# A change to a kernel

A Trainium2 kernel in Tile for eight cores. Each change is traced through the code before it is run; then its result is given, and at the end why.

## The inputs

From the reference program:

~~~python
D_MODEL = 1024
BATCH = 1
SEQ = 512
DEPTH = 1
D_CONV = 1024
CONV_K = 31
D_RNN = 1280
LRU_HEADS = 16
LRU_BLOCK = D_RNN // LRU_HEADS
LRU_CONV_K = 4
LRU_C = 8.0
D_FF = ((int(math.ceil(8 * D_MODEL / 3)) + 255) // 256) * 256
IN_SPLITS = (2 * D_CONV, D_RNN, D_RNN, D_MODEL, D_MODEL)
D_IN = sum(IN_SPLITS)
EPS = 1e-6
kernel_name = "hybrid_conformer_conv_rglru_gated_block"
_drawn_inputs = setup_float32
def setup_float32(seed: int = 0) -> dict:
    key = jax.random.key(0)
    ks = jax.random.split(key, 32)
    f32 = jnp.float32
    L = DEPTH
    def nrm(k, shape, fan_in, scale=1.0):
        return jax.random.normal(k, shape, f32) * (scale * fan_in ** -0.5)
    def small(k, shape, s=0.02):
        return jax.random.normal(k, shape, f32) * s
    x = jax.random.normal(ks[0], (BATCH, SEQ, D_MODEL), f32)
    a0 = jax.random.uniform(ks[16], (L, D_RNN), f32, 0.9, 0.999)
    lru_lambda = jnp.log(a0) - jnp.log1p(-a0)
    return {
        "x": x,
        "norm1_g": 1.0 + small(ks[1], (L, D_MODEL)),
        "w_in": nrm(ks[2], (L, D_MODEL, D_IN), D_MODEL),
        "b_in": small(ks[3], (L, D_IN)),
        "conv_dw_w": nrm(ks[4], (L, CONV_K, D_CONV), CONV_K),
        "conv_dw_b": small(ks[5], (L, D_CONV)),
        "conv_ln_g": 1.0 + small(ks[6], (L, D_CONV)),
        "conv_ln_b": small(ks[7], (L, D_CONV)),
        "conv_w_out": nrm(ks[8], (L, D_CONV, D_MODEL), D_CONV),
        "conv_b_out": small(ks[9], (L, D_MODEL)),
        "lru_conv_w": nrm(ks[10], (L, LRU_CONV_K, D_RNN), LRU_CONV_K),
        "lru_conv_b": small(ks[11], (L, D_RNN)),
        "lru_wa": nrm(ks[12], (L, LRU_HEADS, LRU_BLOCK, LRU_BLOCK), LRU_BLOCK),
        "lru_ba": small(ks[13], (L, D_RNN)),
        "lru_wx": nrm(ks[14], (L, LRU_HEADS, LRU_BLOCK, LRU_BLOCK), LRU_BLOCK),
        "lru_bx": small(ks[15], (L, D_RNN)),
        "lru_lambda": lru_lambda,
        "lru_w_out": nrm(ks[17], (L, D_RNN, D_MODEL), D_RNN),
        "w_mix_out": nrm(ks[18], (L, D_MODEL, D_MODEL), D_MODEL),
        "norm2_g": 1.0 + small(ks[19], (L, D_MODEL)),
        "ffn_w1": nrm(ks[20], (L, D_MODEL, D_FF), D_MODEL),
        "ffn_w3": nrm(ks[21], (L, D_MODEL, D_FF), D_MODEL),
        "ffn_w2": nrm(ks[22], (L, D_FF, D_MODEL), D_FF),
        "norm_f_g": 1.0 + small(ks[23], (D_MODEL,)),
    }
def setup_float32(seed=0):
    import zlib
    import numpy as np
    out = dict(_drawn_inputs(seed))
    spreads = {}
    factors = {'norm1_g': 5.179,
     'b_in': 2.971,
     'conv_dw_b': 16.362,
     'conv_ln_g': 40.078,
     'conv_ln_b': 42.212,
     'conv_b_out': 30.379,
     'lru_conv_b': 11.073,
     'lru_ba': 41.321,
     'lru_bx': 35.742,
     'norm2_g': 16.303,
     'norm_f_g': 24.489}
    for name, (base, spread) in spreads.items():
        noise = np.random.default_rng([zlib.crc32(name.encode()), seed]).standard_normal(out[name].shape)
        drawn = base * np.exp(spread * noise) if base else spread * noise
        out[name] = __import__('jax').numpy.asarray(drawn.astype(out[name].dtype))
    for name, factor in factors.items():
        out[name] = (out[name] * factor).astype(out[name].dtype)
    return out
def setup_inputs():
    return {k: jnp.asarray(v).astype(jnp.bfloat16) for k, v in setup_float32(0).items()}
~~~

## The kernel

This version passes the check below.

~~~python
from concourse import bass, mybir
from concourse.masks import make_identity
AF = mybir.ActivationFunctionType
ALU = mybir.AluOpType
E = mybir.EngineType
BF = mybir.dt.bfloat16
F32 = mybir.dt.float32
EIGHT = ("core_a", "core_b", "hbm")
GROUPS = [list(range(8))]
EPS = 1e-6
def input_shard_spec():
    return {
        "conv_dw_w": (None, None, EIGHT),
        "conv_dw_b": (None, EIGHT),
        "lru_conv_w": (None, None, EIGHT),
        "lru_conv_b": (None, EIGHT),
        "lru_wa": (None, EIGHT, None, None),
        "lru_wx": (None, EIGHT, None, None),
        "lru_ba": (None, EIGHT),
        "lru_bx": (None, EIGHT),
        "lru_lambda": (None, EIGHT),
        "ffn_w1": (None, None, EIGHT),
        "ffn_w3": (None, None, EIGHT),
        "ffn_w2": (None, EIGHT, None),
    }
def bc(ap, dim, n):
    a = ap.unsqueeze(dim)
    shape = list(a.shape)
    shape[dim] = n
    return a.broadcast_to(shape)
def kernel(tc, ins, outs):
    nc = tc.nc
    out = outs[0]
    from contextlib import ExitStack
    with ExitStack() as es:
        es.enter_context(nc.allow_low_precision("bf16 activations"))
        es.enter_context(nc.allow_non_contiguous_dma("weight slices"))
        es.enter_context(tc.manual_schedule(engines={E.PE, E.Activation, E.DVE, E.Pool, E.SP}))
        P = es.enter_context(tc.sbuf_pool(name="sb", bufs=1))
        PS = es.enter_context(tc.psum_pool(name="ps", bufs=8))
        reuse = dict(hs="junk0", gel0="junk1", gel1="thg", snd_h0="s8a", snd_h1="s8b",
                     xc="x0", xg="a_sb", xn="T0", un="T1", mb="hT4", squ="u2", sqx="hT6",
                     s1_0="x0", s1_1="x1", s1_2="x2", s3_0="hT0", s3_1="hT1", s3_2="hT2", sl_0="hT3", sl_1="hT4",
                     sl_2="s8a", fT0="a_sb", fT1="u2", fT2="s8b", snd_f0="T0", snd_f1="T1", snd_f2="A0", snd_f3="A1",
                     snd_o0="hT5", snd_o1="hT6", snd_o2="hT0", snd_o3="hT1", jo0="A20", jo1="A21", jo2="hT2", jo3="hT3", th00="x0", th01="x1", th10="x2", th11="x3", tha="y0",
                     snd_g="y1", mw2="hold", mw4="junk0", mw6="y0", w1_1="ma1",  IX0="th00", IX1="th10", mult0="y0m", mult1="y1m", w1_0="w_gab")
        def sb(shape, dt, name):
            return P.tile(shape, dt, name=name, tag=reuse.get(name, name))
        def ps(shape=(128, 512), dt=F32):
            return PS.tile(list(shape), dt, name="ps", tag="ps")
        def mm(o, l, r, start, stop, **kw):
            nc.tensor.matmul(o, lhsT=l, rhs=r, start=start, stop=stop, skip_group_check=True, **kw)
        rcv_g = sb([128, 8, 2, 64], BF, "rcv_g")
        rcv_h = sb([128, 8, 64], BF, "rcv_h")
        rcv_t = sb([128, 2, 64], BF, "rcv_t")
        rcv_u = sb([128, 8, 64], BF, "rcv_u")
        rcv_x = [sb([128, 8, 2, 64], BF, f"rcv_x{i}") for i in range(4)]
        rcv_r = sb([128, 8, 64], F32, "rcv_r")
        NJ = 4
        rcv_f = [sb([128, 1024], BF, f"rcv_f{j}") for j in range(NJ)]
        rcv_o = [sb([128, 1024], BF, f"rcv_o{j}") for j in range(NJ)]
        shared = [rcv_g, rcv_h, rcv_t, rcv_u, *rcv_x, rcv_r, *rcv_f, *rcv_o]
        cc = es.enter_context(
            tc.collective(replica_groups=GROUPS, shared_outs=[t[:] for t in shared], sems=len(shared))
        )
        nsem = [0]
        def a2a(dst, src):
            s = cc.sems[nsem[0]]
            nsem[0] += 1
            inc = cc.remote_dma_broadcast_einops(dst, src, remote_sem=s, rearrange="R p S f -> S p R f")
            cc.wait_inc(s, inc, acquire=[dst])
        def ag(dst, src):
            s = cc.sems[nsem[0]]
            nsem[0] += 1
            inc = cc.remote_dma_broadcast_einops(dst, src, remote_sem=s, repeat="R p f -> S p R f")
            cc.wait_inc(s, inc, acquire=[dst])
        wz = sb([128, 512], BF, "wz")
        nc.vector.memset(wz[:], 0.0)
        pw = ps()
        for i in range(9):
            mm(pw[:], wz[:, 0:128], wz[:], True, True)
        r1 = sb([8, 128], BF, "r1")
        rA = sb([14, 80], BF, "rA")
        rB = sb([6, 80], BF, "rB")
        rC = sb([34, 128], BF, "rC")
        rD = sb([26, 128], BF, "rD")
        x_sb = [sb([128, 1024], BF, f"x{i}") for i in range(4)]
        for i in range(4):
            (nc.sync if i % 2 == 0 else nc.scalar).dma_start(out=x_sb[i][:], in_=ins["x"][0, i * 128:(i + 1) * 128, :])
            if i == 0:
                nc.sync.dma_start(out=r1[:], in_=ins["norm1_g"][0].rearrange("(k p) -> k p", p=128))
        pid = nc.sync.partition_id()
        b_in = ins["b_in"]
        epst = sb([128, 1], F32, "epst")
        nc.gpsimd.memset(epst[:], EPS)
        hold = sb([128, 1], F32, "hold")
        nc.gpsimd.memset(hold[:], 0.0)
        ident = sb([128, 128], BF, "ident")
        make_identity(nc, ident[:])
        U = sb([128, 4, 540], BF, "U")
        nc.gpsimd.memset(U[:, :, 0:32], 0.0)
        zp = [sb([80, 515], BF, f"zp{h}") for h in range(2)]
        for h in range(2):
            nc.gpsimd.memset(zp[h][:, 0:3], 0.0)
        W4 = sb([128, 4, 8], F32, "W4")
        nc.gpsimd.memset(W4[:], 0.0)
        for o, n in ((4, "lru_lambda"), (0, "lru_ba"), (2, "lru_bx")):
            nc.gpsimd.dma_start(out=rB[o:o + 2, :], in_=ins[n][0].rearrange("(h p) -> h p", p=80))
        wab = [sb([80, 2, 80], BF, n) for n in ("lwa", "lwx")]
        w_in = ins["w_in"][0].rearrange("(k p) c -> p k c", p=128)
        def win(off, per, name, pieces):
            t = sb([128, 8, per], BF, name)
            n = 8 // pieces
            for i in range(pieces):
                nc.sync.dma_start(out=t[:, i * n:(i + 1) * n, :],
                                  in_=w_in[:, i * n:(i + 1) * n, bass.ds(pid * per + off, per)])
            return t
        w_rx = win(2048, 160, "w_rx", 2)
        for j, c in ((0, 2048), (2, 3328)):
            nc.sync.dma_start(out=rA[j:j + 2, :],
                              in_=b_in[0, bass.ds(pid * 160 + c, 160)].rearrange("(h p) -> h p", p=80))
        w_a = win(0, 128, "w_a", 2)
        for j, c in ((32, 0), (33, 1024)):
            nc.sync.dma_start(out=rC[j:j + 1, :], in_=b_in[:, bass.ds(pid * 128 + c, 128)])
        w_g = win(1024, 128, "w_g", 2)
        w_rg = win(3328, 160, "w_rg", 2)
        nc.sync.dma_start(out=rD[0:2, :], in_=b_in[0, bass.ds(pid * 256 + 4608, 256)].rearrange("(b p) -> b p", p=128))
        w_gab = win(4608, 256, "w_gab", 2)
        x_own = sb([64, 1024], BF, "x_own")
        nc.sync.dma_start(out=x_own[:], in_=ins["x"][0, bass.ds(pid * 64, 64), :])
        lw = sb([128, 10, 1024], BF, "lw")
        lwv = ins["lru_w_out"][0].rearrange("(r p) c -> p r c", p=160)
        for i in range(4):
            nc.sync.dma_start(out=lw[:, 2 * i:2 * i + 2, :], in_=lwv[0:128, 2 * i:2 * i + 2, :])
        lwt = ins["lru_w_out"][0].rearrange("(r p) c -> r p c", p=160)
        for i in range(2):
            nc.sync.dma_start(out=lw[:, 8 + i, :], in_=lwt[:, 128 + 16 * i:144 + 16 * i, :])
        bout = sb([1, 1024], BF, "bout")
        nc.sync.dma_start(out=bout[:], in_=ins["conv_b_out"][:, :])
        cw = sb([128, 8, 1024], BF, "cw")
        cwv = ins["conv_w_out"][0].rearrange("(k p) c -> p k c", p=128)
        for i in range(4):
            nc.sync.dma_start(out=cw[:, i * 2:(i + 1) * 2, :], in_=cwv[:, i * 2:(i + 1) * 2, :])
        mwv = ins["w_mix_out"][0].rearrange("(k p) c -> p k c", p=128)
        mwk = [None] * 8
        def load_mix(k, n):
            t = sb([128, n, 1024], BF, f"mw{k}")
            nc.sync.dma_start(out=t[:], in_=mwv[:, k:k + n, :])
            for i in range(n):
                mwk[k + i] = t[:, i, :]
        warm = sb([128, 1], F32, "warm")
        nc.scalar.activation(out=warm[:], in_=epst[:], func=AF.Sqrt)
        ones = sb([128, 128], BF, "ones")
        nc.vector.memset(ones[:], 1.0)
        quad = sb([128, 128], F32, "quad")
        sdel = sb([128, 32], BF, "sdel")
        nc.vector.tensor_tensor(out=sdel[:], in0=ident[:, 0:32], in1=ident[:, 32:64], op=ALU.add)
        for j in (2, 3):
            nc.vector.tensor_tensor(out=sdel[:], in0=sdel[:], in1=ident[:, j * 32:(j + 1) * 32], op=ALU.add)
        sel = sb([128, 32], BF, "sel")
        nc.vector.memset(sel[:, 16:32], 0.0)
        nc.vector.tensor_tensor(out=sel[:, 0:16], in0=sdel[:, 0:16], in1=sdel[:, 16:32], op=ALU.add)
        for q in range(4):
            nc.vector.tensor_copy(out=quad[:, q * 32:(q + 1) * 32], in_=sdel[:])
        def turn(rows, n, w, name):
            t = ps((w, n), BF)
            nc.tensor.transpose(t[:], rows[:], ident[:n, :n])
            c = sb([w, n], F32, name)
            nc.vector.tensor_copy(out=c[:], in_=t[:])
            return c
        ss = [sb([128, 1], F32, f"ss{i}") for i in range(4)]
        rs = [sb([128, 1], F32, f"rs{i}") for i in range(4)]
        dg = [sb([128, 128], BF, f"dg{i}") for i in range(4)]
        junk = [sb([128, 1024], BF, f"junk{i}") for i in range(2)]
        def sq_act(i):
            nc.scalar.activation(out=junk[0][:], in_=x_sb[i][:], func=AF.Square, accum_out=ss[i][:])
        def sq_dve(i):
            nc.vector.scalar_tensor_tensor(out=junk[1][:], in0=x_sb[i][:], scalar=1.0, in1=x_sb[i][:],
                                           op0=ALU.mult, op1=ALU.mult, accum_out=ss[i][:])
        def rsq(i):
            nc.scalar.activation(out=ss[i][:], in_=ss[i][:], func=AF.Sqrt, scale=1.0 / 1024, bias=epst[:])
        def dgs(i):
            nc.vector.reciprocal(out=rs[i][:], in_=ss[i][:])
            nc.vector.tensor_scalar(out=dg[i][:], in0=ident[:], scalar1=rs[i][:], scalar2=None, op0=ALU.mult)
        hTp = [sb([128, 2, 512], BF, f"hT{2 * i}") for i in range(4)]
        hT = [hTp[k // 2][:, k % 2, :] for k in range(8)]
        def turn_x(half):
            tk = [ps() for _ in range(4)]
            for i in range(2):
                for k in range(8):
                    c = k % 2 * 256 + i * 128
                    mm(tk[k // 2][:, c:c + 128], x_sb[half * 2 + i][:, k * 128:(k + 1) * 128],
                       dg[half * 2 + i][:], i == 0 and k % 2 == 0, True)
            return tk
        def evac_x(half, i, tk, ks=(0, 1)):
            o = hTp[i][:, :, half * 256:half * 256 + 256]
            t = tk[i][:].rearrange("p (k t) -> p k t", k=2)
            if i % 2 == 0:
                for k in ks:
                    nc.scalar.activation(out=o[:, k, :], in_=t[:, k, :], func=AF.Copy, scale=g1[:, 2 * i + k:2 * i + k + 1])
            else:
                nc.vector.tensor_tensor(out=o, in0=t, in1=bc(g1[:, 2 * i:2 * i + 2], 2, 256), op=ALU.mult)
        def proj(w, c0, m, t=None, ks=range(8), ts=slice(0, 512)):
            t = ps() if t is None else t
            for k in ks:
                mm(t[:m, 0:ts.stop - ts.start], w[:, k, c0:c0 + m], hT[k][:, ts], k == 0, k == 7)
            return t
        tr1 = ps((128, 8), BF)
        nc.tensor.transpose(tr1[:], r1[:], ident[:8, :8])
        sq_act(0)
        rsq(0)
        sq_dve(1)
        rsq(1)
        dgs(0)
        nc.gpsimd.dma_start(out=rA[4:12, :], in_=ins["lru_conv_w"][0].rearrange("k (h p) -> (k h) p", p=80))
        sq_act(2)
        g1 = sb([128, 8], F32, "g1")
        nc.vector.tensor_copy(out=g1[:], in_=tr1[:])
        dgs(1)
        nc.gpsimd.dma_start(out=rA[12:14, :], in_=ins["lru_conv_b"][0].rearrange("(h p) -> h p", p=80))
        tkA = turn_x(0)
        rsq(2)
        sq_dve(3)
        evac_x(0, 0, tkA, (0,))
        rsq(3)
        evac_x(0, 0, tkA, (1,))
        dgs(2)
        dgs(3)
        nc.gpsimd.dma_start(out=rC[0:31, :], in_=ins["conv_dw_w"][0])
        nc.gpsimd.dma_start(out=rC[31:32, :], in_=ins["conv_dw_b"][:, :])
        for t, n in zip(wab, ("lru_wa", "lru_wx")):
            nc.gpsimd.dma_start(out=t[:], in_=ins[n][0].rearrange("h i j -> i h j"))
        for i in range(1, 4):
            evac_x(0, i, tkA)
        tkB = turn_x(1)
        for i in range(4):
            evac_x(1, i, tkB)
        cA = turn(rA, 14, 80, "cA")
        d4 = sb([80, 8, 80], BF, "d4")
        nc.gpsimd.tensor_tensor(out=d4[:], in0=bc(ident[:80, :80], 1, 8), in1=bc(cA[:, 4:12], 2, 80), op=ALU.mult)
        for o, n in ((2, "conv_ln_g"), (10, "conv_ln_b"), (18, "norm2_g")):
            nc.gpsimd.dma_start(out=rD[o:o + 8, :], in_=ins[n][0].rearrange("(k p) -> k p", p=128))
        half = (slice(0, 256), slice(256, 512))
        trx = [[ps(), ps()], None]
        for k in range(8):
            for h in range(2):
                proj(w_rx, h * 80, 80, trx[0][h], (k,), half[0])
        cB = turn(rB, 6, 80, "cB")
        trx[1] = [ps(), ps()]
        for k in range(8):
            for h in range(2):
                proj(w_rx, h * 80, 80, trx[1][h], (k,), half[1])
        hb = sb([80, 4], F32, "hb")
        nc.vector.tensor_scalar(out=hb[:], in0=cB[:, 0:4], scalar1=0.5, scalar2=None, op0=ALU.mult)
        sp4 = sb([80, 2], F32, "sp4")
        nc.scalar.activation(out=sp4[:], in_=cB[:, 4:6], func=AF.Softplus, scale=-1.0)
        nc.scalar.activation(out=warm[:], in_=epst[:], func=AF.Tanh)
        xb = [sb([80, 512], BF, f"xb{h}") for h in range(2)]
        for h in range(2):
            nc.vector.tensor_scalar(out=zp[h][:, 3:259], in0=trx[0][h][:80, 0:256],
                                    scalar1=cA[:, h:h + 1], scalar2=None, op0=ALU.add)
        nc.scalar.activation(out=zp[0][:, 259:515], in_=trx[1][0][:80, 0:256], func=AF.Identity, bias=cA[:, 0:1])
        nc.vector.tensor_scalar(out=zp[1][:, 259:515], in0=trx[1][1][:80, 0:256], scalar1=cA[:, 1:2], scalar2=None,
                                op0=ALU.add)
        ta = proj(w_a, 0, 128)
        cC = turn(rC, 34, 128, "cC")
        a_sb = sb([128, 512], BF, "a_sb")
        nc.scalar.activation(out=a_sb[:], in_=ta[:], func=AF.Identity, bias=cC[:, 32:33])
        nc.vector.tensor_scalar(out=sp4[:], in0=sp4[:], scalar1=4.0, scalar2=None, op0=ALU.mult)
        hbg = sb([128, 1], F32, "hbg")
        nc.vector.tensor_scalar(out=hbg[:], in0=cC[:, 33:34], scalar1=0.5, scalar2=None, op0=ALU.mult)
        for q in range(2):
            for h in range(2):
                t = ps()
                for k in range(4):
                    mm(t[:80, 0:256], d4[:, 2 * k + h, :], zp[h][:, k + q * 256:k + q * 256 + 256], k == 0, k == 3)
                nc.vector.tensor_scalar(out=xb[h][:, q * 256:q * 256 + 256], in0=t[:80, 0:256],
                                        scalar1=cA[:, 12 + h:13 + h], scalar2=None, op0=ALU.add)
        for g in range(4):
            for j in range(4):
                n = 8 if j < 3 else 7
                src = cC[32 * g:32 * (g + 1), (2 - j) % 4:31:4]
                nc.gpsimd.tensor_scalar(out=W4[32 * j:32 * (j + 1), g, 8 - n:8], in0=src[:, 0:n],
                                        scalar1=0.5, scalar2=None, op0=ALU.mult)
        cL = sb([128, 4, 8, 32], BF, "cL")
        nc.gpsimd.tensor_tensor(
            out=cL[:].rearrange("p g i c -> p (g i) c"),
            in0=bc(sdel[:], 1, 32),
            in1=bc(W4[:].rearrange("p g i -> p (g i)"), 2, 32),
            op=ALU.mult,
        )
        th = [[sb([80, 512], F32, f"th{h}{gi}") for gi in range(2)] for h in range(2)]
        y = [sb([80, 512], F32, f"y{h}") for h in range(2)]
        T = [sb([80, 512], F32, f"T{h}") for h in range(2)]
        A = [sb([80, 512], F32, f"A{h}") for h in range(2)]
        A2 = [sb([80, 512], F32, f"A2{h}") for h in range(2)]
        V = T
        IX = [sb([80, 512], BF, f"IX{h}") for h in range(2)]
        def gates(h):
            for gi in range(2):
                t = ps()
                mm(t[:80, :], wab[gi][:, h, :], xb[h][:], True, True)
                nc.scalar.activation(out=th[h][gi][:], in_=t[:80, :], func=AF.Tanh, scale=0.5,
                                     bias=hb[:, 2 * gi + h:2 * gi + h + 1])
        def decay(h):
            nc.scalar.activation(out=T[h][:], in_=y[h][:], func=AF.Tanh)
            nc.scalar.activation(out=A2[h][:], in_=y[h][:], func=AF.Exp, scale=-2.0)
            nc.scalar.activation(out=A[h][:], in_=y[h][:], func=AF.Exp, scale=-1.0)
        def y_of(h):
            nc.vector.tensor_scalar(out=y[h][:], in0=th[h][0][:], scalar1=1.0, scalar2=sp4[:, h:h + 1], op0=ALU.add,
                                    op1=ALU.mult)
        def ix_of(h):
            nc.vector.scalar_tensor_tensor(out=IX[h][:], in0=th[h][1][:], scalar=1.0, in1=xb[h][:], op0=ALU.add,
                                           op1=ALU.mult)
        def v_of(h):
            nc.vector.scalar_tensor_tensor(out=V[h][:], in0=A2[h][:], scalar=1.0, in1=T[h][:], op0=ALU.add,
                                           op1=ALU.mult)
        tg = proj(w_g, 0, 128, None, range(0, 4))
        gates(0)
        gates(1)
        y_of(0)
        ix_of(0)
        y_of(1)
        proj(w_g, 0, 128, tg, range(4, 8))
        thg = sb([128, 512], BF, "thg")
        nc.scalar.activation(out=thg[:], in_=tg[:], func=AF.Tanh, scale=0.5, bias=hbg[:])
        u2 = sb([128, 512], BF, "u2")
        nc.vector.scalar_tensor_tensor(out=u2[:], in0=thg[:], scalar=1.0, in1=a_sb[:], op0=ALU.add, op1=ALU.mult)
        decay(0)
        decay(1)
        trg = [proj(w_rg, 0, 80), proj(w_rg, 80, 80)]
        for g in range(4):
            for j in range(4):
                o = U[32 * j:32 * (j + 1), g, 28 + j:540]
                i_ = u2[32 * g:32 * (g + 1), 0:512 - j]
                (nc.gpsimd if j == 3 else nc.vector).tensor_copy(out=o, in_=i_)
        ix_of(1)
        mu_ = [sb([80, 512], BF, f"mult{h}") for h in range(2)]
        hs = sb([80, 2, 512], BF, "hs")
        for h in range(2):
            v_of(h)
            nc.scalar.activation(out=mu_[h][:], in_=V[h][:], func=AF.Sqrt, scale=0.25)
        for h in range(2):
            nc.vector.tensor_tensor(out=IX[h][:], in0=IX[h][:], in1=mu_[h][:], op=ALU.mult)
            nc.vector.tensor_tensor_scan(out=hs[:, h, :], data0=A[h][:], data1=IX[h][:], initial=0.0,
                                         op0=ALU.mult, op1=ALU.add)
        cD = turn(rD, 26, 128, "cD")
        hbd = sb([128, 2], F32, "hbd")
        nc.vector.tensor_scalar(out=hbd[:], in0=cD[:, 0:2], scalar1=0.5, scalar2=None, op0=ALU.mult)
        tcv = ps()
        for i in range(8):
            for g in range(4):
                mm(tcv[32 * g:32 * (g + 1), :], cL[:, g, i, :], U[:, g, 4 * i:4 * i + 512], i == 0, i == 7,
                   tile_position=(0, 32 * g))
        snd_u = sb([128, 512], BF, "snd_u")
        nc.scalar.activation(out=snd_u[:], in_=tcv[:], func=AF.Identity, bias=cC[:, 31:32])
        a2a(rcv_u[:], snd_u[:].rearrange("p (s t) -> p s t", s=8))
        nc.scalar.copy(out=warm[:], in_=hold[:])
        load_mix(0, 2)
        load_mix(2, 2)
        squ = sb([128, 8, 64], BF, "squ")
        nc.gpsimd.tensor_tensor(out=squ[:], in0=rcv_u[:], in1=rcv_u[:], op=ALU.mult)
        for h in range(2):
            gel = sb([80, 512], BF, f"gel{h}")
            nc.scalar.activation(out=gel[:], in_=trg[h][:80, :], func=AF.Gelu_apprx_tanh, bias=cA[:, 2 + h:3 + h])
            snd_h = sb([80, 512], BF, f"snd_h{h}")
            nc.vector.tensor_tensor(out=snd_h[:], in0=hs[:, h, :], in1=gel[:], op=ALU.mult)
            sv = snd_h[:].rearrange("p (s t) -> p s t", s=8)
            if h == 0:
                a2a(rcv_h[0:80], sv)
            else:
                s = cc.sems[nsem[0]]
                nsem[0] += 1
                inc = cc.remote_dma_broadcast_einops(rcv_h[80:128], sv[0:48], remote_sem=s,
                                                     rearrange="R p S f -> S p R f")
                for i in range(2):
                    inc += cc.remote_dma_broadcast_einops(rcv_t[:, i, :], sv[48 + 16 * i:64 + 16 * i], remote_sem=s,
                                                          rearrange="R p S f -> S (R p) f")
                cc.wait_inc(s, inc, acquire=[rcv_h[80:128], rcv_t[:]])
        load_mix(4, 2)
        f2 = lambda t: t[:].rearrange("p s h t -> p s (h t)")
        snd_g = sb([128, 8, 2, 64], BF, "snd_g")
        tha = sb([128, 2, 512], BF, "tha")
        def gate_mm(gi, t=None):
            t = proj(w_gab, gi * 128, 128) if t is None else t
            nc.scalar.activation(out=tha[:, gi, :], in_=t[:], func=AF.Tanh, scale=0.5, bias=hbd[:, gi:gi + 1])
        def gate_fin(gi):
            nc.vector.tensor_scalar(out=snd_g[:, :, gi, :], in0=tha[:, gi, :].rearrange("p (s t) -> p s t", s=8),
                                    scalar1=0.5, scalar2=0.5, op0=ALU.mult, op1=ALU.add)
        gate_mm(0)
        gate_fin(0)
        gate = rcv_g[:].rearrange("p r b t -> p (r b) t")
        tgb = proj(w_gab, 128, 128, None, range(0, 2))
        ps_mu = ps()
        for r in range(8):
            mm(ps_mu[:, 0:64], ones[:], rcv_u[:, r, :], r == 0, r == 7)
        proj(w_gab, 128, 128, tgb, range(2, 4))
        ps_sq = ps()
        for r in range(8):
            mm(ps_sq[:, 0:64], ones[:], squ[:, r, :], r == 0, r == 7)
        proj(w_gab, 128, 128, tgb, range(4, 8))
        ps_b = ps()
        def lru_out():
            for r in range(10):
                rhs = rcv_h[:, r, :] if r < 8 else rcv_t[:, r - 8, :]
                for c in range(8):
                    mm(ps_b[:, c * 64:(c + 1) * 64], lw[:, r, c * 128:(c + 1) * 128], rhs, r == 0 and c == 0, r == 9)
        mu = sb([128, 64], F32, "mu")
        nc.vector.tensor_scalar(out=mu[:], in0=ps_mu[:, 0:64], scalar1=1.0 / 1024, scalar2=None, op0=ALU.mult)
        var = sb([128, 64], F32, "var")
        mu2 = sb([128, 64], F32, "mu2")
        nc.vector.tensor_tensor(out=mu2[:], in0=mu[:], in1=mu[:], op=ALU.mult)
        xc = sb([128, 8, 64], BF, "xc")
        nc.vector.tensor_tensor(out=xc[:], in0=rcv_u[:], in1=bc(mu[:], 1, 8), op=ALU.subtract)
        nc.vector.scalar_tensor_tensor(out=var[:], in0=ps_sq[:, 0:64], scalar=1.0 / 1024, in1=mu2[:], op0=ALU.mult,
                                       op1=ALU.subtract)
        nc.vector.tensor_scalar(out=var[:], in0=var[:], scalar1=0.0, scalar2=EPS, op0=ALU.max, op1=ALU.add)
        nc.scalar.activation(out=var[:], in_=var[:], func=AF.Sqrt)
        nc.scalar.activation(out=warm[:], in_=epst[:], func=AF.Silu)
        rv = sb([128, 64], F32, "rv")
        nc.vector.reciprocal(out=rv[:], in_=var[:])
        xg = sb([128, 8, 64], BF, "xg")
        nc.vector.tensor_tensor(out=xg[:], in0=xc[:], in1=bc(cD[:, 2:10], 2, 64), op=ALU.mult)
        gate_mm(1, tgb)
        xn = sb([128, 8, 64], BF, "xn")
        un = sb([128, 8, 64], BF, "un")
        for q in range(2):
            k4 = slice(4 * q, 4 * q + 4)
            nc.vector.tensor_tensor(out=xn[:, k4, :], in0=xg[:, k4, :], in1=bc(rv[:], 1, 4), op=ALU.mult)
            if q == 0:
                gate_fin(1)
                a2a(f2(rcv_g), f2(snd_g))
            nc.vector.tensor_tensor(out=xn[:, k4, :], in0=xn[:, k4, :], in1=bc(cD[:, 10 + 4 * q:14 + 4 * q], 2, 64),
                                    op=ALU.add)
            nc.scalar.activation(out=un[:, k4, :], in_=xn[:, k4, :], func=AF.Silu)
        FT = ((0, 128), (128, 128), (256, 96))
        w1k, w3k = [], []
        def load_up(i, which):
            lst, n, nm = ((w1k, "ffn_w1", "w1"), (w3k, "ffn_w3", "w3"))[which]
            v = ins[n][0].rearrange("(k p) c -> p k c", p=128)
            t = sb([128, 4, 352], BF, f"{nm}_{i}")
            nc.sync.dma_start(out=t[:], in_=v[:, i * 4:(i + 1) * 4, :])
            lst += [t[:, k, :] for k in range(4)]
        load_up(0, 0)
        load_mix(6, 2)
        load_up(0, 1)
        v3 = lambda t: t[:].rearrange("p (c t) -> p c t", c=8)
        lru_out()
        mb = sb([128, 8, 64], BF, "mb")
        nc.vector.tensor_tensor(out=mb[:], in0=v3(ps_b), in1=gate[:, 8:16, :], op=ALU.mult)
        ps_x = [ps() for _ in range(4)]
        for c in range(8):
            mm(ps_x[c // 2][:, c % 2 * 64:c % 2 * 64 + 64], x_own[:, c * 128:(c + 1) * 128], ident[:64, :64], c % 2 == 0,
               False)
        ps_a = [ps(), ps()]
        for c in range(8):
            mm(ps_a[c // 4][:, c % 4 * 64:c % 4 * 64 + 64], bout[:, c * 128:(c + 1) * 128], ones[0:1, 0:64], c % 4 == 0,
               False)
        for ks, hf in (((0, 1, 2, 3), (0, 1)), ((4, 5, 6, 7), (0,)), ((4, 5, 6, 7), (1,))):
            for k in ks:
                for h in hf:
                    for c in range(4 * h, 4 * h + 4):
                        mm(ps_a[h][:, c % 4 * 64:c % 4 * 64 + 64], cw[:, k, c * 128:(c + 1) * 128], un[:, k, :], False, k == 7)
        ma = [sb([128, 4, 64], BF, f"ma{h}") for h in range(2)]
        for h in range(2):
            k4 = slice(4 * h, 4 * h + 4)
            nc.vector.tensor_tensor(out=ma[h][:], in0=ps_a[h][:, 0:256].rearrange("p (c t) -> p c t", c=4),
                                    in1=gate[:, k4, :], op=ALU.mult)
            nc.vector.tensor_tensor(out=ma[h][:], in0=ma[h][:], in1=mb[:, k4, :], op=ALU.add)
        snd_x = [sb([128, 2, 64], BF, f"snd_x{i}") for i in range(4)]
        sqx = sb([128, 8, 64], BF, "sqx")
        def mix(i, ks):
            for c in range(2):
                for k in ks:
                    mm(ps_x[i][:, c * 64:(c + 1) * 64], mwk[k][:, (2 * i + c) * 128:(2 * i + c + 1) * 128],
                       ma[k // 4][:, k % 4, :], False, k == 7)
        mix(0, range(0, 4))
        mix(1, range(0, 4))
        for i in range(4):
            mix(i, range(4 if i < 2 else 0, 8))
            xq = ps_x[i][:, 0:128].rearrange("p (c t) -> p c t", c=2)
            nc.vector.tensor_tensor(out=snd_x[i][:], in0=xq, in1=bc(cD[:, 18 + 2 * i:20 + 2 * i], 2, 64), op=ALU.mult)
            ag(rcv_x[i][:].rearrange("p r c t -> p r (c t)"), snd_x[i][:].rearrange("p c t -> p (c t)"))
            nc.scalar.activation(out=sqx[:, 2 * i:2 * i + 2, :], in_=xq, func=AF.Square)
        load_up(1, 0)
        load_up(1, 1)
        w2 = [sb([n, 1024], BF, f"w2_{i}") for i, (o, n) in enumerate(FT)]
        for t, (o, n) in zip(w2, FT):
            nc.sync.dma_start(out=t[:], in_=ins["ffn_w2"][0, o:o + n, :])
        gF = sb([128, 256], BF, "gF")
        for q in range(4):
            nc.sync.dma_start(
                out=gF[q * 32:(q + 1) * 32, :],
                in_=bc(ins["norm_f_g"][q * 256:(q + 1) * 256], 0, 32),
            )
        x2r = sb([128, 8, 80], BF, "x2r")
        nc.gpsimd.memset(x2r[:, :, 64:80], 0.0)
        ps_v = ps()
        up = [[ps(), ps()] for _ in FT]
        def ffn_up(fi, cs):
            o, n = FT[fi]
            for w, t in zip((w1k, w3k), up[fi]):
                for c in cs:
                    mm(t[:n, :].rearrange("p (r t) -> p r t", r=8), w[c][:, o:o + n], rcv_x[c // 2][:, :, c % 2, :],
                       c == 0, c == 7)
        ffn_up(0, (0, 1))
        for r in range(8):
            mm(ps_v[:, 0:64], ones[:], sqx[:, r, :], r == 0, r == 7)
        rstd = sb([128, 64], F32, "rstd")
        nc.scalar.activation(out=rstd[:], in_=ps_v[:, 0:64], func=AF.Sqrt, scale=1.0 / 1024, bias=epst[:])
        nc.vector.reciprocal(out=rstd[:], in_=rstd[:])
        ag(rcv_r[:], rstd[:])
        for i in range(4):
            nc.scalar.copy(out=x2r[:, 2 * i:2 * i + 2, 0:64], in_=ps_x[i][:, 0:128].rearrange("p (c t) -> p c t", c=2))
        nc.scalar.activation(out=warm[:], in_=epst[:], func=AF.Silu)
        rB_ = rcv_r[:].rearrange("p r t -> p (r t)")
        ffn_up(0, (2, 3))
        for fi in (1, 2):
            ffn_up(fi, (0, 1, 2, 3))
        fT = []
        for fi, (o, n) in enumerate(FT):
            ffn_up(fi, range(4, 8))
            s1 = sb([n, 512], F32, f"s1_{fi}")
            s3 = sb([n, 512], BF, f"s3_{fi}")
            f = sb([n, 512], BF, f"fT{fi}")
            nc.vector.tensor_tensor(out=s1[:], in0=up[fi][0][:n, :], in1=rB_[:n, :], op=ALU.mult)
            sl = sb([n, 512], BF, f"sl_{fi}")
            nc.scalar.activation(out=sl[:], in_=s1[:], func=AF.Silu)
            nc.vector.tensor_tensor(out=s3[:], in0=up[fi][1][:n, :], in1=rB_[:n, :], op=ALU.mult)
            sjt = lambda t: t[:].rearrange("k (s j t) -> k j s t", s=8, j=NJ)
            nc.vector.tensor_tensor(out=f[:].rearrange("k (j s t) -> k j s t", s=8, j=NJ), in0=sjt(sl), in1=sjt(s3),
                                    op=ALU.mult)
            fT.append(f)
        nc.scalar.activation(out=warm[:], in_=epst[:], func=AF.Sqrt)
        down = {}
        CHUNKS = {j: ((0, 512), (512, 1024)) for j in range(NJ - 1)}
        CHUNKS[NJ - 1] = ((0, 512), (512, 768), (768, 1024))
        def ffn_down(j, fis, cs=None):
            if j not in down:
                down[j] = [ps() for _ in CHUNKS[j]]
            for fi in fis:
                w = fT[fi][:, j * 128:(j + 1) * 128]
                for c, (a, b) in enumerate(CHUNKS[j]):
                    if cs is None or c in cs:
                        mm(down[j][c][:, 0:b - a], w, w2[fi][:, a:b], fi == 0, fi == 2)
        sfs = {}
        def evac(j, c):
            if j not in sfs:
                sfs[j] = sb([128, 1024], BF, f"snd_f{j}")
            a, b = CHUNKS[j][c]
            if c == 1:
                nc.vector.tensor_copy(out=sfs[j][:, a:b], in_=down[j][c][:, 0:b - a])
            else:
                nc.scalar.copy(out=sfs[j][:, a:b], in_=down[j][c][:, 0:b - a])
        def scatter(j, done=()):
            for c in range(len(CHUNKS[j])):
                if c not in done:
                    evac(j, c)
            sf = sfs[j]
            send_f(j, ((0, 1024),))
        def send_f(j, cols):
            if (j, 0) not in fsem:
                fsem[j, 0] = cc.sems[nsem[0]]
                nsem[0] += 1
                fsem[j, 1] = 0
            for a, b in cols:
                fsem[j, 1] += cc.remote_dma_broadcast_einops(rcv_f[j][:, a:b], sfs[j][:, a:b], remote_sem=fsem[j, 0],
                                                             rearrange="R (S p) f -> S (R p) f")
                if b == 1024:
                    cc.wait_inc(fsem[j, 0], fsem[j, 1], acquire=[rcv_f[j][:]])
        fsem = {}
        ov = out[0].rearrange("(r j t) c -> j r t c", r=8, j=NJ)
        so, pg, snd_o = {}, {}, {}
        def weigh(j):
            pg[j] = sb([128, 256], F32, f"pg{j}")
            nc.vector.tensor_tensor(out=pg[j][:], in0=pso[j], in1=gF[:], op=ALU.mult)
        def gather(j, now=True):
            po = pso[j]
            for q in range(4):
                mm(po[32 * q:32 * q + 32], sel[:], rcv_f[j][:, q * 256:(q + 1) * 256], False, True,
                   tile_position=(0, 32 * q))
            jo = sb([128, 256], BF, f"jo{j}")
            so[j] = sb([128, 1], F32, f"so{j}")
            nc.scalar.activation(out=jo[:], in_=po, func=AF.Square, accum_out=so[j][:])
            if now:
                weigh(j)
        def finish(j):
            pp = ps()
            mm(pp[:, 0:1], quad[:], so[j][:], True, True)
            ro = sb([128, 1], F32, f"ro{j}")
            nc.scalar.activation(out=ro[:], in_=pp[:, 0:1], func=AF.Sqrt, scale=1.0 / 1024, bias=epst[:])
            nc.vector.reciprocal(out=ro[:], in_=ro[:])
            so_ = sb([128, 256], BF, f"snd_o{j}")
            nc.vector.tensor_scalar(out=so_[:], in0=pg[j][:], scalar1=ro[:], scalar2=None, op0=ALU.mult)
            snd_o[j] = so_
        def gather_out(j):
            so_ = snd_o[j]
            s = cc.sems[nsem[0]]
            nsem[0] += 1
            inc = 0
            for q in range(4):
                inc += cc.remote_dma_broadcast_einops(rcv_o[j][:, q * 256:(q + 1) * 256], so_[32 * q:32 * q + 16, :],
                                                      remote_sem=s, repeat="R t f -> S (R t) f")
            cc.wait_inc(s, inc, acquire=[rcv_o[j][:]])
            nc.sync.dma_start(out=ov[j], in_=rcv_o[j][:])
        pso = {}
        def residual(j):
            pso[j] = ps()[:, 0:256]
            for c in range(2):
                for q in range(4):
                    mm(pso[j][32 * q:32 * q + 32, c * 128:c * 128 + 128], x2r[:, 2 * q + c, j * 16:j * 16 + 32], ident[:],
                       c == 0, False, tile_position=(0, 32 * q))
        ffn_down(0, (0, 1))
        ffn_down(1, (0,))
        ffn_down(0, (2,))
        scatter(0)
        ffn_down(1, (1, 2))
        scatter(1)
        residual(0)
        ffn_down(2, (0, 1, 2))
        scatter(2)
        residual(1)
        gather(0)
        ffn_down(3, (0, 1, 2), (0,))
        finish(0)
        evac(3, 0)
        gather(1, False)
        ffn_down(3, (0, 1, 2), (1,))
        evac(3, 1)
        send_f(3, ((0, 512),))
        weigh(1)
        ffn_down(3, (0, 1, 2), (2,))
        evac(3, 2)
        send_f(3, ((512, 1024),))
        gather_out(0)
        finish(1)
        gather_out(1)
        residual(2)
        gather(2)
        residual(3)
        finish(2)
        gather_out(2)
        gather(3)
        finish(3)
        gather_out(3)
~~~

## The check

Each version is built for the chip and then run in the instruction-level simulator with its race detector on. The run must end, and the outputs must be finite and agree with the reference within bounds. A version can fail by a data race, a semaphore race, a deadlock, NaN or inf, wrong values, a read of memory that it has not written, or a refusal by the build. The simulator fills memory that was never written with NaN and refuses most reads of bytes that still belong to an earlier tile. Tile gives a tile its slot at its first write; tiles of one tag take their slots in the order in which the code first writes them, while other ready work may be reordered; a deadlock over slots is found when the kernel is built.

## Change 1, to the kernel above

~~~diff
--- before.py
+++ after.py
@@ -54,7 +54,9 @@
         rcv_h = sb([128, 8, 64], BF, "rcv_h")
         rcv_t = sb([128, 2, 64], BF, "rcv_t")
         rcv_u = sb([128, 8, 64], BF, "rcv_u")
-        rcv_x = [sb([128, 8, 2, 64], BF, f"rcv_x{i}") for i in range(4)]
+        XC = ((0, 1), (1, 2), (2, 4), (4, 6), (6, 8))
+        rcv_x = [sb([128, 8, b - a, 64], BF, f"rcv_x{i}") for i, (a, b) in enumerate(XC)]
+        xcol = [rcv_x[i][:, :, c - a, :] for i, (a, b) in enumerate(XC) for c in range(a, b)]
         rcv_r = sb([128, 8, 64], F32, "rcv_r")
         NJ = 4
         rcv_f = [sb([128, 1024], BF, f"rcv_f{j}") for j in range(NJ)]
@@ -359,7 +361,7 @@
         load_mix(0, 2)
         load_mix(2, 2)
         squ = sb([128, 8, 64], BF, "squ")
-        nc.gpsimd.tensor_tensor(out=squ[:], in0=rcv_u[:], in1=rcv_u[:], op=ALU.mult)
+        nc.gpsimd.tensor_tensor(out=squ[:, 0:4, :], in0=rcv_u[:, 0:4, :], in1=rcv_u[:, 0:4, :], op=ALU.mult)
         for h in range(2):
             gel = sb([80, 512], BF, f"gel{h}")
             nc.scalar.activation(out=gel[:], in_=trg[h][:80, :], func=AF.Gelu_apprx_tanh, bias=cA[:, 2 + h:3 + h])
@@ -387,8 +389,8 @@
         def gate_fin(gi):
             nc.vector.tensor_scalar(out=snd_g[:, :, gi, :], in0=tha[:, gi, :].rearrange("p (s t) -> p s t", s=8),
                                     scalar1=0.5, scalar2=0.5, op0=ALU.mult, op1=ALU.add)
+        nc.scalar.activation(out=squ[:, 4:8, :], in_=rcv_u[:, 4:8, :], func=AF.Square)
         gate_mm(0)
-        gate_fin(0)
         gate = rcv_g[:].rearrange("p r b t -> p (r b) t")
         tgb = proj(w_gab, 128, 128, None, range(0, 2))
         ps_mu = ps()
@@ -418,9 +420,9 @@
         nc.scalar.activation(out=var[:], in_=var[:], func=AF.Sqrt)
         nc.scalar.activation(out=warm[:], in_=epst[:], func=AF.Silu)
         rv = sb([128, 64], F32, "rv")
-        nc.vector.reciprocal(out=rv[:], in_=var[:])
         xg = sb([128, 8, 64], BF, "xg")
         nc.vector.tensor_tensor(out=xg[:], in0=xc[:], in1=bc(cD[:, 2:10], 2, 64), op=ALU.mult)
+        nc.vector.reciprocal(out=rv[:], in_=var[:])
         gate_mm(1, tgb)
         xn = sb([128, 8, 64], BF, "xn")
         un = sb([128, 8, 64], BF, "un")
@@ -428,11 +430,13 @@
             k4 = slice(4 * q, 4 * q + 4)
             nc.vector.tensor_tensor(out=xn[:, k4, :], in0=xg[:, k4, :], in1=bc(rv[:], 1, 4), op=ALU.mult)
             if q == 0:
-                gate_fin(1)
-                a2a(f2(rcv_g), f2(snd_g))
+                gate_fin(0)
             nc.vector.tensor_tensor(out=xn[:, k4, :], in0=xn[:, k4, :], in1=bc(cD[:, 10 + 4 * q:14 + 4 * q], 2, 64),
                                     op=ALU.add)
             nc.scalar.activation(out=un[:, k4, :], in_=xn[:, k4, :], func=AF.Silu)
+            if q == 0:
+                gate_fin(1)
+                a2a(f2(rcv_g), f2(snd_g))
         FT = ((0, 128), (128, 128), (256, 96))
         w1k, w3k = [], []
         def load_up(i, which):
@@ -448,10 +452,6 @@
         lru_out()
         mb = sb([128, 8, 64], BF, "mb")
         nc.vector.tensor_tensor(out=mb[:], in0=v3(ps_b), in1=gate[:, 8:16, :], op=ALU.mult)
-        ps_x = [ps() for _ in range(4)]
-        for c in range(8):
-            mm(ps_x[c // 2][:, c % 2 * 64:c % 2 * 64 + 64], x_own[:, c * 128:(c + 1) * 128], ident[:64, :64], c % 2 == 0,
-               False)
         ps_a = [ps(), ps()]
         for c in range(8):
             mm(ps_a[c // 4][:, c % 4 * 64:c % 4 * 64 + 64], bout[:, c * 128:(c + 1) * 128], ones[0:1, 0:64], c % 4 == 0,
@@ -461,27 +461,32 @@
                 for h in hf:
                     for c in range(4 * h, 4 * h + 4):
                         mm(ps_a[h][:, c % 4 * 64:c % 4 * 64 + 64], cw[:, k, c * 128:(c + 1) * 128], un[:, k, :], False, k == 7)
+        ps_x = [ps() for _ in range(2)]
+        ps_v = ps_x[1][:, 256:320]
+        for c in range(8):
+            mm(ps_x[c // 4][:, c % 4 * 64:c % 4 * 64 + 64], x_own[:, c * 128:(c + 1) * 128], ident[:64, :64], c % 4 == 0,
+               False)
         ma = [sb([128, 4, 64], BF, f"ma{h}") for h in range(2)]
         for h in range(2):
             k4 = slice(4 * h, 4 * h + 4)
             nc.vector.tensor_tensor(out=ma[h][:], in0=ps_a[h][:, 0:256].rearrange("p (c t) -> p c t", c=4),
                                     in1=gate[:, k4, :], op=ALU.mult)
             nc.vector.tensor_tensor(out=ma[h][:], in0=ma[h][:], in1=mb[:, k4, :], op=ALU.add)
-        snd_x = [sb([128, 2, 64], BF, f"snd_x{i}") for i in range(4)]
+        snd_x = [sb([128, b - a, 64], BF, f"snd_x{i}") for i, (a, b) in enumerate(XC)]
         sqx = sb([128, 8, 64], BF, "sqx")
-        def mix(i, ks):
-            for c in range(2):
-                for k in ks:
-                    mm(ps_x[i][:, c * 64:(c + 1) * 64], mwk[k][:, (2 * i + c) * 128:(2 * i + c + 1) * 128],
-                       ma[k // 4][:, k % 4, :], False, k == 7)
-        mix(0, range(0, 4))
-        mix(1, range(0, 4))
-        for i in range(4):
-            mix(i, range(4 if i < 2 else 0, 8))
-            xq = ps_x[i][:, 0:128].rearrange("p (c t) -> p c t", c=2)
-            nc.vector.tensor_tensor(out=snd_x[i][:], in0=xq, in1=bc(cD[:, 18 + 2 * i:20 + 2 * i], 2, 64), op=ALU.mult)
+        def mix(c, ks):
+            for k in ks:
+                mm(ps_x[c // 4][:, c % 4 * 64:c % 4 * 64 + 64], mwk[k][:, c * 128:(c + 1) * 128],
+                   ma[k // 4][:, k % 4, :], False, k == 7)
+        for c in range(4):
+            mix(c, range(0, 4))
+        for i, (a, b) in enumerate(XC):
+            for c in range(a, b):
+                mix(c, range(4 if c < 4 else 0, 8))
+            xq = ps_x[a // 4][:, a % 4 * 64:(a % 4 + b - a) * 64].rearrange("p (c t) -> p c t", c=b - a)
+            nc.vector.tensor_tensor(out=snd_x[i][:], in0=xq, in1=bc(cD[:, 18 + a:18 + b], 2, 64), op=ALU.mult)
             ag(rcv_x[i][:].rearrange("p r c t -> p r (c t)"), snd_x[i][:].rearrange("p c t -> p (c t)"))
-            nc.scalar.activation(out=sqx[:, 2 * i:2 * i + 2, :], in_=xq, func=AF.Square)
+            nc.scalar.activation(out=sqx[:, a:b, :], in_=xq, func=AF.Square)
         load_up(1, 0)
         load_up(1, 1)
         w2 = [sb([n, 1024], BF, f"w2_{i}") for i, (o, n) in enumerate(FT)]
@@ -495,28 +500,29 @@
             )
         x2r = sb([128, 8, 80], BF, "x2r")
         nc.gpsimd.memset(x2r[:, :, 64:80], 0.0)
-        ps_v = ps()
         up = [[ps(), ps()] for _ in FT]
         def ffn_up(fi, cs):
             o, n = FT[fi]
             for w, t in zip((w1k, w3k), up[fi]):
                 for c in cs:
-                    mm(t[:n, :].rearrange("p (r t) -> p r t", r=8), w[c][:, o:o + n], rcv_x[c // 2][:, :, c % 2, :],
+                    mm(t[:n, :].rearrange("p (r t) -> p r t", r=8), w[c][:, o:o + n], xcol[c],
                        c == 0, c == 7)
-        ffn_up(0, (0, 1))
+        for fi in range(3):
+            ffn_up(fi, (0,))
+        ffn_up(0, (1,))
         for r in range(8):
-            mm(ps_v[:, 0:64], ones[:], sqx[:, r, :], r == 0, r == 7)
+            mm(ps_v, ones[:], sqx[:, r, :], False, r == 7)
         rstd = sb([128, 64], F32, "rstd")
-        nc.scalar.activation(out=rstd[:], in_=ps_v[:, 0:64], func=AF.Sqrt, scale=1.0 / 1024, bias=epst[:])
+        nc.scalar.activation(out=rstd[:], in_=ps_v, func=AF.Sqrt, scale=1.0 / 1024, bias=epst[:])
         nc.vector.reciprocal(out=rstd[:], in_=rstd[:])
         ag(rcv_r[:], rstd[:])
-        for i in range(4):
-            nc.scalar.copy(out=x2r[:, 2 * i:2 * i + 2, 0:64], in_=ps_x[i][:, 0:128].rearrange("p (c t) -> p c t", c=2))
+        for i in range(2):
+            nc.scalar.copy(out=x2r[:, 4 * i:4 * i + 4, 0:64], in_=ps_x[i][:, 0:256].rearrange("p (c t) -> p c t", c=4))
         nc.scalar.activation(out=warm[:], in_=epst[:], func=AF.Silu)
         rB_ = rcv_r[:].rearrange("p r t -> p (r t)")
         ffn_up(0, (2, 3))
         for fi in (1, 2):
-            ffn_up(fi, (0, 1, 2, 3))
+            ffn_up(fi, (1, 2, 3))
         fT = []
         for fi, (o, n) in enumerate(FT):
             ffn_up(fi, range(4, 8))
~~~

### Trace

1. The hunks in order.
 - `XC` and five `rcv_x` tiles replace four; `xcol` lists eight APs; `shared`, and with it `sems=len(shared)`, grows by one.
 - `squ` is computed by Pool for r 0:4 and by ScalarE for r 4:8 (tag `u2`).
 - `gate_fin(0)`, `gate_fin(1)`, `a2a(f2(rcv_g), ...)` and the `rv` reciprocal move later (tags `y0`, `y1`).
 - `ps_x` shrinks from four PSUM tiles to two, is first written after `ps_a`, and `ps_v` becomes columns 256:320 of `ps_x[1]`.
 - `mix` works per column block c; `snd_x` has five tiles; sends and `sqx` follow `XC`.
 - `ffn_up` reads `xcol[c]`; all three `up` pairs open early; the `ps_v` matmuls use start False; the `x2r` copies go by four.

2. Semaphores: is `cc.sems` long enough? `shared` has 4 + 5 + 1 + 4 + 4 = 18 entries. The uses are rcv_u 1, rcv_h 2 (the second also covers rcv_t), rcv_g 1, rcv_x 5, rcv_r 1, rcv_f 4 (`send_f` takes one per j), rcv_o 4, which is 18. Index 17 is the last, and no semaphore serves two transfers. The order of claims is a Python order, identical on all cores. Closed.

3. Shapes of `XC`. The widths are 1, 1, 2, 2, 2. `xcol` yields c = 0 from tile 0, 1 from tile 1, 2 and 3 from tile 2 (inner 0, 1), 4 and 5 from tile 3, 6 and 7 from tile 4. Each is [128, 8, 64], which fits the output view `"p (r t) -> p r t"`. For i = 0 `ag` sends [128, 64] into [128, 8, 64]; for i = 4, [128, 128] into [128, 8, 128]. Bytes per partition are 2048·2 + ... : 8·8·64·2 = 8 KiB in both versions before padding. A 64-element send is also what `a2a(rcv_u[:], ...)` moves per destination. The APs are built before the data arrives, while the reads lie after `cc.wait_inc(s, inc, acquire=[dst])` in code order, as for `gate`, whose AP also precedes its transfer.

4. `squ`: does ScalarE's half have a producer and a slot? The Pool line is the first write of `squ`; it waits for `u2`, last read by the U copies. The ScalarE line reads `rcv_u[:, 4:8, :]`, whose `acquire` came before, and writes the other half. The matmuls `squ[:, r, :]` for r = 0..7 read both. On the ScalarE queue the Square sits behind both Gelus and ahead of the tanh of `gate_mm(0)`. For its input it waits for every core's `snd_u`, which is sent earlier on every core and depends on nothing after it. No cycle.

5. The moved gate lines. ScalarE writes `tha[:, 0]` in `gate_mm(0)`, then `var` Sqrt, Silu warm, `tha[:, 1]` in `gate_mm(1, tgb)`, then `un` q = 0. DVE runs mu, mu2, xc, var, xg, rv, xn multiply, `gate_fin(0)`, xn add, `gate_fin(1)`. Could the two queues block each other? `var` Sqrt needs DVE's max/add, which is earlier than `rv`; `gate_fin(0)` needs a tanh issued long before; `un` needs the xn add, which is ahead of `gate_fin(1)`. `gate_fin(1)` needs the second tanh, ahead of `un`. Every edge points backward in code. `rv` is still written before its first read. `snd_g` is full before the `a2a`, since both halves precede it. `mw6` (tag `y0`) waits for `tha`'s readers; `load_mix(6, 2)` comes after both in code. Closed.

6. PSUM slots, eight banks. First writes run ps_b, ps_a ×2, ps_x ×2, then up ×6. When the third `ffn_up(fi, (0,))` starts, `ps_x` holds two and `up` six: exactly eight. Can the last `up` tiles get slots? ps_b is freed by `mb`, ps_a by the two `ma` multiplies, tgb, ps_mu and ps_sq by earlier reads; none of those wait for these matmuls. `ps_v` takes no slot of its own, so the `ps_v` matmuls that follow need no ninth bank. Next, `ffn_down(0, (0, 1))` asks for two: `ps_x` is free after the `x2r` copies, which need only `ps_v` and mix results, and the up tiles are free after s1 and s3. No slot cycle.

7. Written bits in the shared bank. For `ps_x[1]`, `x_own` c = 4 has start True with M = 128, so it clears the bits of the whole bank in all four quadrants; c = 5, 6, 7 at columns 64:256 find clear bits and overwrite. Mix matmuls all use False and add. Does 256:320, which holds NaN, get added to? Its bits were cleared by c = 4 and nothing else writes those columns, so `mm(ps_v, ones[:], sqx[:, 0, :], False, ...)` overwrites and r = 1..7 add. The Trainium skill's page on PSUM describes this idiom: first_mm only on the first matmul in a bank, with disjoint columns for later groups. No start True follows in that bank before its last read. `ps_x[0]` is the same with c = 0.

8. Same-bank traffic. In the old code each mix send read a bank that PE no longer wrote until release. Now, for i = 0, DVE (`snd_x[0]`) and ScalarE (`sqx[:, 0:1]`) read columns 0:64 of `ps_x[0]` while PE's next program step is `mix(1, range(4, 8))` into columns 64:128 of the same bank. The Trainium skill's PSUM page makes any two engines on one bank and quadrant a collision, even at disjoint columns. Is the pair ordered? Both accesses are to one tile `ps_x[0]`, and Tile serializes any same-bank pair of two engines within a tensor, columns apart or not. `ps_x[1]`'s slice `ps_v` is a view of that same tile, so the `ps_v` matmuls likewise wait for the DVE read of `snd_x[4]`. The wait cannot cycle: DVE and ScalarE reads of block c depend only on matmuls before them. DVE against ScalarE reads fall under the same rule. PE against PE: `x_own` has K = 64 at row 0 and the mix K = 128, with queue order; both start at row 0, so they are not two disjoint row tiles.

9. Mix indices. c = 0..3 first take k = 0..3, then 4..7 in the loop; c = 4..7 take 0..7. Slices for (a, b) = (2, 4): `ps_x[0]` 128:256; (4, 6): `ps_x[1]` 0:128; (6, 8): 128:256. No chunk crosses a bank. `cD[:, 18 + a:18 + b]` ends at 26. `sqx` columns 0..7 are all written, and the `x2r` copies read 0:256 of each bank, leaving `ps_v` out.

10. `ffn_up` coverage. fi = 0: 0; 1; 2, 3; 4–7. fi = 1, 2: 0; 1, 2, 3; 4–7. Each c once, start at 0, stop at 7. `w1_1` (tag `ma1`) waits for the mix reads of `ma[1]`, all ahead on PE, and only c ≥ 4 uses it.

11. Weighing. No fault was found. The riskiest new access is PE writing `ps_x` beside DVE and ScalarE reads of the same bank; it is closed by the blocks being views of one tile, which Tile orders by bank. The second is the start-False `ps_v`, closed by the start at c = 4. The remaining doubt is the builder's handling of the width-1 sends. The forecast is a pass.

Verdict before the run: it passes the check (chance of passing: 88 in 100).

### Result

The version passed the check.

## Why change 1 passed

A near version deadlocked:

~~~text
concourse.bass_interp.DeadlockException: Deadlock detected!
Tile ps_962 (needed by I-968, InstMatmult from kernel.py::52) is waiting for a slot of tag 'ps' (without tag= or offset=, a tile's tag is its name) of pool 'ps' (bufs=8); all of that tag's slots are held by ps_832, ps_833, ps_834, ps_835, ps_958, ps_959, ps_960, ps_961.
If the tiles on a line above must be live at the same time, raise bufs= for their tag or give some of them another tag.
Core 0, ins I-969, InstMatmult from kernel.py::52 deadlocked waiting for instruction I-968, InstMatmult from kernel.py::52 to start in instruction I-969
[cut]
~~~

From that version to this one (the hunks that bear on the fault; 2 others are left out):

~~~diff
--- before.py
+++ after.py
@@ -462,7 +462,8 @@
                     for c in range(4 * h, 4 * h + 4):
                         mm(ps_a[h][:, c % 4 * 64:c % 4 * 64 + 64], cw[:, k, c * 128:(c + 1) * 128], un[:, k, :], False, k == 7)
-        ps_x = [ps() for _ in range(4)]
+        ps_x = [ps() for _ in range(2)]
+        ps_v = ps_x[1][:, 256:320]
         for c in range(8):
-            mm(ps_x[c // 2][:, c % 2 * 64:c % 2 * 64 + 64], x_own[:, c * 128:(c + 1) * 128], ident[:64, :64], c % 2 == 0,
+            mm(ps_x[c // 4][:, c % 4 * 64:c % 4 * 64 + 64], x_own[:, c * 128:(c + 1) * 128], ident[:64, :64], c % 4 == 0,
                False)
         ma = [sb([128, 4, 64], BF, f"ma{h}") for h in range(2)]
@@ -500,5 +501,4 @@
         x2r = sb([128, 8, 80], BF, "x2r")
         nc.gpsimd.memset(x2r[:, :, 64:80], 0.0)
-        ps_v = ps()
         up = [[ps(), ps()] for _ in FT]
         def ffn_up(fi, cs):
@@ -512,11 +512,11 @@
         ffn_up(0, (1,))
         for r in range(8):
-            mm(ps_v[:, 0:64], ones[:], sqx[:, r, :], r == 0, r == 7)
+            mm(ps_v, ones[:], sqx[:, r, :], False, r == 7)
         rstd = sb([128, 64], F32, "rstd")
-        nc.scalar.activation(out=rstd[:], in_=ps_v[:, 0:64], func=AF.Sqrt, scale=1.0 / 1024, bias=epst[:])
+        nc.scalar.activation(out=rstd[:], in_=ps_v, func=AF.Sqrt, scale=1.0 / 1024, bias=epst[:])
         nc.vector.reciprocal(out=rstd[:], in_=rstd[:])
         ag(rcv_r[:], rstd[:])
-        for i in range(4):
-            nc.scalar.copy(out=x2r[:, 2 * i:2 * i + 2, 0:64], in_=ps_x[i][:, 0:128].rearrange("p (c t) -> p c t", c=2))
+        for i in range(2):
+            nc.scalar.copy(out=x2r[:, 4 * i:4 * i + 4, 0:64], in_=ps_x[i][:, 0:256].rearrange("p (c t) -> p c t", c=4))
         nc.scalar.activation(out=warm[:], in_=epst[:], func=AF.Silu)
         rB_ = rcv_r[:].rearrange("p r t -> p (r t)")
~~~

The closest risk is PSUM slots: tag `ps` has `bufs=8`, and the new loop `for fi in range(3): ffn_up(fi, (0,))` opens all six `up` tiles before the `ps_v` matmuls.

This version fits exactly: `ps_x = [ps() for _ in range(2)]` plus six `up` tiles is eight, and `ps_v = ps_x[1][:, 256:320]` needs no ninth.

The near version kept four `ps_x` tiles and a separate `ps_v`. Its message lists eight holders. By their consecutive numbers, `ps_832` to `ps_835` are the four `ps_x` tiles and `ps_958` to `ps_961` the first two `up` pairs, since `ps_v`, created just before `up`, is first written only after them; `ps_962` is then `up[2][0]`. `ps_x` is released only after the `x2r` copies. On ScalarE these follow `rstd`, which needs the `ps_v` matmuls, and those stand behind the blocked matmul on PE. The `up` tiles wait for the later `s1` and `s3` reads. That closes the cycle. The slot count comes from code and message.

The fold is sound by the PSUM skill page: `c % 4 == 0` starts once per bank, in `ps_x[1]` at c = 4, clearing that bank's bits, so the first start-False `ps_v` matmul overwrites disjoint columns and the rest add. Engine conflicts within the shared bank are ordered because Tile serializes same-bank pairs within one tensor.

On a chip. No chip run of this version is shown, and a pass in the simulator leaves that open.

The trace in hindsight. The forecast was right. Step 6 decided it: two `ps_x` and six `up` tiles make eight, with `ps_v` taking no slot. Step 7 closed the accumulation risk and step 8 the shared bank.

Step 2 is false in "no semaphore serves two transfers": the second `rcv_h` semaphore serves three broadcasts, `send_f(3, ...)` uses one for two, and `gather_out` uses one for four. Its totals, 18 entries and 18 claims, are right.

Step 7's "which holds NaN" is a guess, since the slot had earlier tiles; its argument does not need it. The pass settles step 11's doubt about width-1 sends for the checker.

To carry over. When matmuls that open new PSUM tiles are moved ahead of the work that releases older ones, count the live tiles of the tag at each first write against `bufs`; if a later group is folded into an older bank, check that one start clears it and that the columns are disjoint.
